# A change to a kernel

A Trainium2 kernel in raw Bass. Each change is traced through the code before it is run; then its result is given, and at the end why.

## The inputs

From the reference program:

~~~python
D_MODEL = 1024
BATCH = 1
SEQ = 512
DEPTH = 2
GRID_W = 64
CTX_LEN = 256
N_MOD = 6
LN_EPS = 1e-6
DEEPNORM_ALPHA = (2 * DEPTH) ** 0.25
DEEPNORM_BETA = (8 * DEPTH) ** -0.25
MLA_HEADS = 8
MLA_Q_RANK = 384
MLA_KV_RANK = 256
MLA_NOPE = 64
MLA_ROPE = 32
MLA_V = 64
MLA_SCALE = (MLA_NOPE + MLA_ROPE) ** -0.5
ROPE_BASE = 10000.0
ATTN_BLOCK = 128
GLA_HEADS = 4
GLA_DK = 64
GLA_DV = 128
GLA_GATE_RANK = 16
GLA_TAU = 16.0
GLA_CHUNK = 64
EV_WIDTHS = (MLA_Q_RANK, MLA_KV_RANK, MLA_ROPE,
             GLA_HEADS * GLA_DK, GLA_HEADS * GLA_DK, GLA_HEADS * GLA_DV, GLA_HEADS * GLA_DV,
             GLA_GATE_RANK, GLA_GATE_RANK)
EV_SPLITS = tuple(sum(EV_WIDTHS[:i + 1]) for i in range(len(EV_WIDTHS) - 1))
EV_IN = sum(EV_WIDTHS)
MIX_OUT = MLA_HEADS * MLA_V + GLA_HEADS * GLA_DV
RG_WIDTH = 1280
RG_BLOCKS = 10
RG_BW = RG_WIDTH // RG_BLOCKS
RG_CONV = 4
RG_CONV_LEFT = 2
RG_C = 8.0
PEER_HEADS = 8
PEER_NK = 128
PEER_N = PEER_NK * PEER_NK
PEER_TOPK = 16
~~~

The reference program's inputs, by name, type and shape:

~~~text
x: float32 [1, 512, 1024]
c: float32 [1, 1024]
ctx: float32 [1, 256, 1024]
c_ctx: float32 [1024]
mod_w: float32 [2, 1024, 6144]
mod_b: float32 [2, 6144]
ln_g: float32 [2, 2, 1024]
ln_b: float32 [2, 2, 1024]
ev_w_in: float32 [1, 1024, 2240]
ev_q_norm: float32 [1, 384]
ev_kv_norm: float32 [1, 256]
ev_w_uq: float32 [1, 384, 768]
ev_w_ukv: float32 [1, 256, 1024]
ev_gla_wa2: float32 [1, 2, 16, 256]
ev_gla_ba: float32 [1, 2, 256]
ev_gla_norm: float32 [1, 512]
ev_w_out: float32 [1, 1024, 1024]
od_w_in: float32 [1, 1024, 2560]
od_conv_w: float32 [1, 4, 1280]
od_conv_b: float32 [1, 1280]
od_gate_w: float32 [1, 2, 2, 10, 128, 128]
od_gate_b: float32 [1, 2, 2, 1280]
od_lambda: float32 [1, 2, 1280]
od_w_out: float32 [1, 1280, 1024]
peer_wq: float32 [2, 1024, 2048]
peer_k1: float32 [2, 128, 128]
peer_k2: float32 [2, 128, 128]
peer_u: float32 [2, 16384, 1024]
peer_v: float32 [2, 16384, 1024]
~~~

## The kernel

This version passes the check below. Parts that the changes do not touch are left out, as marked.

~~~python
from contextlib import ExitStack, contextmanager
from itertools import count
import itertools
import numpy as np
import concourse.bass as bass
from concourse import mybir
F32 = mybir.dt.float32
F16 = mybir.dt.float16
I32 = mybir.dt.int32
U32 = mybir.dt.uint32
ALU = mybir.AluOpType
ACT = mybir.ActivationFunctionType
AX = mybir.AxisListType
P = 128
D = 1024
KD = D // P
SEQ, CTX = 512, 256
TOK = CTX + SEQ
TILES = TOK // P
CTX_TILES = CTX // P
N_MOD = 6
# ... lines 22 to 24 left out
HALVES = ((0, 512), (512, 256))
HEADS, Q_RANK, KV_RANK, NOPE, ROPE, V_DIM = 8, 384, 256, 64, 32, 64
MLA_SCALE = (NOPE + ROPE) ** -0.5
GH, GDK, GDV, GRANK, TAU, CHUNK = 4, 64, 128, 16, 16.0, 64
CHUNKS = TOK // CHUNK
CTX_CHUNKS = CTX // CHUNK
C_Q, C_KV, C_GQ, C_GK, C_GG, C_MISC, N_PROJ = 0, 3, 5, 7, 9, 13, 14
GAF, GAB, KPE, KPE_SWAPPED = 0, 32, 64, 96
RG_W, RG_N, RG_CONV, RG_LEFT, RG_C = 1280, 10, 4, 2, 8.0
PH, PK, PTOP = 8, 128, 16
PCH = 128
STAGE = count()
@contextmanager
def signals(nc, *names):
    stage = next(STAGE)
    sems = [nc.alloc_semaphore(f"{n}_{stage}") for n in names]
    yield sems
    nc.clear_and_free_semaphores(sems)
    nc.all_engine_barrier()
# ... lines 44 to 59 left out
def modulation_vectors(nc, io, mods, ones, cond, H, ident):
    with ExitStack() as c:
        sb = lambda n, s: c.enter_context(nc.sbuf_tensor(n, s, F32))
# ... lines 63 to 65 left out
        with signals(nc, "cond_in", "bias_in", "silu_done", "prod", "added", "stored", "rows_in",
                     *[f"w_in{j}" for j in range(FIRST)]) as sems:
            cond_in, bias_in, silu_done, prod, added, stored, rows_in = sems[:7]
# ... lines 69 to 71 left out
                def _(sp):
                    sp.dma_start(cond[:, :, :], io["cond"]).then_inc(cond_in, 16)
                    for j in range(FIRST):
                        sp.dma_start(w[j][:, :, :], io["mod_w"][j].rearrange("p (k n) -> p k n", k=KD)).then_inc(w_in[j], 16)
                    sp.wait_ge(added, FIRST)
                    sp.dma_start(mods[:, 0:FIRST * D], rows[:, :]).then_inc(stored, 16)
                    sp.wait_ge(stored, 16)
# ... lines 79 to 100 left out
                def _(dve):
                    nc.vector.memset(ones[:, :], 1.0)
                    dve.wait_ge(bias_in, 16)
                    for j in range(FIRST):
                        dve.wait_ge(prod, j + 1)
                        piece = rows[:, j * 1024:j * 1024 + 1024]
                        nc.vector.tensor_tensor(piece, piece, pm[j][0:2, :], ALU.add).then_inc(added, 1)
def modulate_columns(nc, mods, H, hh, hl, ident, layer, shift, first_tile, tag):
    o_sh, o_sc = (layer * N_MOD + shift) * D, (layer * N_MOD + shift + 1) * D
    tiles = list(range(first_tile, TILES))
    with ExitStack() as c:
        vec = c.enter_context(nc.sbuf_tensor(f"{tag}_vec", [P, 4, D], F32))
# ... lines 113 to 118 left out
                def _(sp):
                    for v in range(2):
                        sp.dma_start(vec[:, 2 * v, :], row_to_all(mods[v, o_sh:o_sh + D], D)).then_inc(vec_in, 16)
                        sp.dma_start(vec[:, 2 * v + 1, :], row_to_all(mods[v, o_sc:o_sc + D], D)).then_inc(vec_in, 16)
# ... lines 123 to 142 left out
                def _(pe):
                    for i, t in enumerate(tiles):
                        pe.wait_ge(modulated, i + 1)
                        if i >= 2:
                            pe.wait_ge(low_done, i - 1)
                        for k in range(KD):
                            last = nc.tensor.transpose(pt[i % 2][:, k, :], tmp[i % 2][:, k * P:k * P + P], ident[:, :])
                        last.then_inc(turned, 1)
                @block.scalar
                def _(act):
                    for i, t in enumerate(tiles):
                        act.wait_ge(turned, i + 1)
                        nc.scalar.activation(hh[:, :, i * P:i * P + P], pt[i % 2][:, :, :], ACT.Copy).then_inc(high_done, 1)
def three_products(high, low, by_high, by_low):
    return (high, by_high), (high, by_low), (low, by_high)
def project_l0(nc, io, hh, hl, PT, V):
    with ExitStack() as c:
        sb = lambda n, s, d=F32: c.enter_context(nc.sbuf_tensor(n, s, d))
# ... lines 161 to 164 left out
        vh = sb("pvh", [P, KD, GH * GDV], F16)
        vl = sb("pvl", [P, KD, GH * GDV], F16)
# ... lines 167 to 169 left out
        with signals(nc, "wv_in", "wv_high", "wv_cut", "v_prod", "v_copied", "w_in0", "w_in1", "w_cut", "prod", "copied",
                     "pown") as (wv_in, wv_high, wv_cut, v_prod, v_copied, w_in0, w_in1, w_cut, prod, copied, pown):
            w_in = (w_in0, w_in1)
            with nc.Block() as block:
                @block.sync
                def _(sp):
                    with sp.Fori(0, N_PROJ // 2) as it:
                        for j in range(2):
                            sp.wait_ge(w_cut, it * 2 + (j + 1))
                            sp.dma_start(w[j][:, :, :], io["ev_w_in"][bass.ds(it * 2 + j, 1)].rearrange("o p (k m) -> p (o k) m", k=KD)).then_inc(w_in[j], 16)
# ... lines 180 to 215 left out
                def _(act):
                    act.sem_inc(copied, 2)
                    act.dma_start(wv[:, :, :], io["ev_w_v"]).then_inc(wv_in, 16)
                    with act.Fori(0, N_PROJ // 2) as it:
                        for j in range(2):
                            act.wait_ge(prod, it * 2 + (j + 3))
                            nc.scalar.activation(PT[:, bass.ds(it * 2 + j, 1), :].rearrange("p o t -> p (o t)"),
                                                 ps[j][:, 0:TOK], ACT.Copy).then_inc(copied, 1)
                @block.vector
                def _(dve):
                    dve.wait_ge(wv_in, 16)
                    nc.vector.tensor_copy(vh[:, :, :], wv[:, :, :]).then_inc(wv_high, 1)
                    dve.wait_ge(wv_high, 1)
                    nc.vector.tensor_tensor(vl[:, :, :], wv[:, :, :], vh[:, :, :], ALU.subtract).then_inc(wv_cut, 1)
# ... lines 230 to 236 stand in the diff
        g = sb("ln_gain", [P, 5])
        eps = sb("ln_eps", [P, 1])
# ... lines 239 to 247 stand in the diff
                    sp.dma_start(g[:, :], io["latent_gain"]).then_inc(ln_in, 16)
# ... lines 249 to 283 stand in the diff
    with ExitStack() as c:
        sb = lambda n, s: c.enter_context(nc.sbuf_tensor(n, s, F32))
        cs = sb("at_cs", [P, TOK])
# ... lines 287 to 305 left out
        with signals(nc, *names) as (cs_in, w_in0, w_in1, q_done, k_done, v_done, q_copied, k_copied, v_copied, roped, score, maxed,
# ... lines 307 to 309 left out
            with nc.Block() as block:
                @block.sync
                def _(sp):
                    sp.dma_start(w[0][:, :, :], io["ev_w_up"][0].rearrange("p (k m) -> p k m", k=5)).then_inc(w_in[0], 16)
                    sp.dma_start(cs[64:128, :], io["rope"]).then_inc(cs_in, 16)
                    for h in range(1, HEADS):
                        if h >= 2:
                            sp.wait_ge(v_done, h - 1)
                        sp.dma_start(w[h % 2][:, :, :], io["ev_w_up"][h].rearrange("p (k m) -> p k m", k=5)).then_inc(w_in[h % 2], 16)
# ... lines 319 to 379 left out
                def _(act):
# ... lines 381 to 387 left out
                    for n in range(STEPS + 1):
                        if n < STEPS:
# ... lines 390 to 392 left out
                            nc.scalar.activation(prob[n % 2][:, 0:keys(n)], A[n % 2][:, 0:keys(n)], ACT.Exp, scale=MLA_SCALE,
                                                 bias=small[:, n % 2, 1:2], accum_out=small[:, n % 2, 2:3]).then_inc(exped, 1)
# ... lines 395 to 437 left out
        sb = lambda n, s: c.enter_context(nc.sbuf_tensor(f"{n}{p}", s, F32))
# ... lines 439 to 480 left out
                def _(pool):
                    nc.gpsimd.memset(reset[:, :, :], 1.0).then_inc(reset_set, 1)
                    pool.wait_ge(reset_set, 1)
                    nc.gpsimd.memset(by_chunk(reset[:, 0, :])[:, :, 0:1], 0.0).then_inc(reset_set, 1)
                    nc.gpsimd.memset(by_chunk(reset[:, 1, :])[:, :, CHUNK - 1:CHUNK], 0.0).then_inc(reset_set, 1)
# ... lines 486 to 589 left out
                def _(act):
                    for d in range(2):
                        act.wait_ge(turned, d + 1)
                        nc.scalar.activation(kwr[:, d, 0:4, :], T[:, 0, :, :], ACT.Copy).then_inc(copied, 1)
                        nc.scalar.activation(kwr[:, d, 4:6, :], T[:, 1, 0:2, :], ACT.Copy).then_inc(copied, 1)
# ... lines 595 to 606 left out
def gla_outputs(nc, V, MIX, keep, p, g):
    with ExitStack() as c:
# ... lines 609 to 611 left out
        with signals(nc, "score", "kept", "out_done", "out_copied") as (score, kept, out_done, out_copied):
            with nc.Block() as block:
# ... lines 614 to 641 left out
                def _(dve):
                    for n in range(2 * TILES):
                        dve.wait_ge(score, n + 1)
                        if n >= 2:
                            dve.wait_ge(out_done, n - 1)
                        for d in range(2):
                            nc.vector.copy_predicated(sc[:, n % 2, d, :], keep[:, d, :], SC[n % 2][d][:, :]).then_inc(kept, 1)
                @block.scalar
                def _(act):
                    for n in range(2 * TILES):
# ... lines 652 to 666 stand in the diff
                    sp.dma_start(gain[:, :], io["gla_gain"]).then_inc(loaded, 16)
                    load_weight_rows(sp, io["ev_w_out"], early["w"], range(KD), early["w_in"])
                    load_norm_rows(sp, io, mods, early["vec"], range(4), early["vec_in"], 0, 0)
                    load_shift_rows(sp, mods, early["mvec"], early["mvec_in"], 0, 3)
                @block.tensor
# ... lines 672 to 689 stand in the diff
                    nc.vector.memset(eps[:, :], EPS).then_inc(eps_set, 1)
                    dve.wait_ge(loaded, 16)
                    dve.wait_ge(gated, 1)
# ... lines 693 to 703 stand in the diff
        g = {"qe": sb("g_qe", [P, 2, 2, TOK]),
             "qs": sb("g_qs", [P, 2, 2, TOK]),
             "ke": sb("g_ke", [P, 2, TOK]),
# ... lines 707 to 709 left out
             "S": sb("g_S", [P, 2, CHUNKS, GDV]),
# ... lines 711 to 715 left out
                def _(sp):
                    sp.dma_start(keep[:, :, :], io["gla_keep"]).then_inc(keep_in, 16)
                    sp.wait_ge(keep_in, 16)
                @block.gpsimd
                def _(pool):
                    nc.gpsimd.memset(g["qe"][:, :, :, :], 0.0)
                    nc.gpsimd.memset(g["sc"][:, :, :, :], 0.0)
                @block.vector
                def _(dve):
                    nc.vector.memset(g["qs"][:, :, :, :], 0.0)
# ... lines 726 to 742 left out
def project_and_norm(nc, io, mods, H, src, w_name, tiles, layer, which, tag, after=None, out=None, later=None, early={}):
    n = len(tiles)
    if after:
        hh, hl, ident, next_layer, shift, HS = after
        rows_of = lambda i: HS if HS is not None and i == n - 1 else tmp[i % 2]
    YB = 3
    nk = src.shape[1] if w_name else 0
    with ExitStack() as c:
        sb = lambda n, s: c.enter_context(nc.sbuf_tensor(f"{tag}_{n}", s, F32))
        vec = early.get("vec", [])
        late = range(len(vec), 4)
        vec = vec + [sb(f"vec{x}", [P, D]) for x in late]
# ... lines 755 to 759 left out
        mv = sb("mv", [P, YB, 4])
        eps = sb("eps", [P, 1])
        ps = [c.enter_context(nc.psum_tensor(f"{tag}_ps{j}", [P, D], F32)) for j in range(2)]
# ... lines 763 to 765 left out
            mw = [sb(f"mw{j}", [P, KD, 512]) for j in range(3)]
            mrows = c.enter_context(nc.sbuf_tensor(f"{tag}_mrows", [2, count * D], F32))
        if after:
# ... lines 769 to 777 stand in the diff
            with nc.Block() as block:
                @block.sync
                def _(sp):
                    if w_name:
                        load_weight_rows(sp, io[w_name], w, late_w, w_in)
                    load_norm_rows(sp, io, mods, vec, late, vec_in, layer, which)
                    if after and "mvec" not in early:
                        load_shift_rows(sp, mods, mvec, mvec_in, next_layer, shift)
                    if later:
                        o = first_vec * D
                        sp.dma_start(mrows[:, :], io["mod_b"][o:o + count * D].rearrange("(o n) -> o n", o=1).broadcast_to([2, count * D])).then_inc(mbias_in, 16)
# ... lines 789 to 794 left out
                        sp.dma_start(mods[:, o:o + count * D], mrows[:, :]).then_inc(mstored, 16)
# ... lines 796 to 853 left out
                def _(dve):
                    step = InOrder(dve, own)
                    nc.vector.memset(eps[:, :], EPS).then_inc(eps_set, 1)
                    dve.wait_ge(vec_in, 64)
                    def gather(i):
                        t, yi = tiles[i], y[i % YB]
                        if i >= YB:
                            dve.wait_ge(normed, i - YB + 1)
                        if w_name:
                            dve.wait_ge(prod, i + 1)
# ... lines 864 to 866 left out
                        nc.vector.tensor_tensor(yi[:, :], f, vec[1 if t < CTX_TILES else 0][:, :], ALU.mult).then_inc(read, 1)
                        dve.wait_ge(read, i + 1)
                        step(nc.vector.scalar_tensor_tensor(yi[:, :], H[:, t, :], ALPHA, yi[:, :], ALU.mult, ALU.add))
                        for h in range(2):
                            step.mark(nc.vector.bn_stats(stats[:, i % YB, h, :], yi[:, h * 512:h * 512 + 512]))
                        step.wait()
# ... lines 873 to 881 stand in the diff
                        dve.wait_ge(normed, i + 1)
                        if i == 0:
                            dve.wait_ge(mvec_in, 64)
                        if i >= 2:
                            dve.wait_ge(turned, i - 1)
                        nc.vector.scalar_tensor_tensor(rows_of(i)[:, :], mvec[:, 2 * v + 1, :], 1.0, H[:, t, :],
                                                       ALU.add, ALU.mult).then_inc(shifting, 1)
                        dve.wait_ge(shifting, i + 1)
                        nc.vector.tensor_tensor(rows_of(i)[:, :], rows_of(i)[:, :], mvec[:, 2 * v, :], ALU.add).then_inc(modulated, 1)
                    def low(i):
                        dve.wait_ge(high_done, i + 1)
                        nc.vector.tensor_tensor(hl[:, :, i * P:i * P + P], pt[i % 2][:, :, :], hh[:, :, i * P:i * P + P],
                                                ALU.subtract).then_inc(low_done, 1)
# ... lines 895 to 899 left out
                    for i in range(n + 3):
                        if i < n:
                            gather(i)
                        if 1 <= i <= n:
                            scale(i - 1)
                        if after and 2 <= i <= n + 1:
                            modulate(i - 2)
                        if after and i >= 3:
# ... lines 908 to 921 stand in the diff
    spans = [(a, min(512, TOK - c0 - a)) for a in range(0, TOK - c0, 512)]
    nt = TILES - first_tile
    with ExitStack() as c:
# ... lines 925 to 933 left out
        with signals(nc, "keys_in", "w_in0", "w_in1", "q_prod", "q_copied", "s_prod", "s_copied", "stored0", "stored1",
                     "w_cut", "pown") as (keys_in, w_in0, w_in1, q_prod, q_copied, s_prod, s_copied, stored0, stored1, w_cut, pown):
            w_in, stored = (w_in0, w_in1), (stored0, stored1)
# ... lines 937 to 939 left out
                def _(sp):
                    sp.dma_start(keys[:, :, :], io["peer_keys"][layer]).then_inc(keys_in, 16)
                    with sp.Fori(0, N // 2) as it:
                        for j in range(2):
                            sp.wait_ge(w_cut, it * 2 + (j + 1))
                            sp.dma_start(w[j][:, :, :], src[bass.ds(it * 2 + j, 1)].rearrange("o p (k m) -> p (o k) m", k=KD)).then_inc(w_in[j], 16)
# ... lines 946 to 1007 left out
def choose_and_activate(nc, io, ident, hh, hl, scores, gates, acts, chosen_rows, chosen_gates, layer, first_tile, sparse, full, HS, u_rows, dots):
# ... lines 1009 to 1025 left out
    SLOTS = PH * PTOP
# ... lines 1027 to 1036 left out
        sb = lambda n, s, d=F32: c.enter_context(nc.sbuf_tensor(f"ca_{n}{layer}", s, d))
# ... lines 1038 to 1119 left out
                def _(sp):
                    sp.dma_start(iota32[:, :], io["iota"]).then_inc(iota_in, 16)
                    for j in range(RING):
                        sp.dma_start(ur[j][:, :, :], u_src[j].rearrange("p (k n) -> p k n", k=KD)).then_inc(u_in[j], 16)
                    with sp.Fori(1, PCH // RING) as k:
                        for j in range(RING):
                            sp.wait_ge(u_cut[j], k * cut[j])
                            sp.dma_start(ur[j][:, :, :], u_src[bass.ds(k * RING + j, 1)].rearrange("o p (k n) -> p (o k) n", k=KD)).then_inc(u_in[j], 16)
# ... lines 1128 to 1370 left out
    GC = 4
    NG = PCH // GC
# ... lines 1373 to 1378 left out
        sb = lambda n, s, d=F32: c.enter_context(nc.sbuf_tensor(f"ex_{n}{layer}", s, d))
        vr = [sb(f"vr{b}", [P, D]) for b in range(GC)]
        gr = sb("gr", [P, NT // P, GC, P])
        ar = [sb(f"ar{b}", [P, NT]) for b in range(GC)]
        vh = [sb(f"vh{b}", [P, GC, D], F16) for b in range(2)]
        vl = [sb(f"vl{b}", [P, GC, D], F16) for b in range(2)]
# ... lines 1385 to 1471 left out
def combine_with_gathers(nc, io, gates, acts, chosen_rows, chosen_gates, HS, ACC, layer, first_tile, mods, early):
    c0 = first_tile * P
    NT = TOK - c0 - P
    GC = 4
    NG = PCH // GC
# ... lines 1477 to 1479 left out
    SLOTS = PH * PTOP // NG
    assert 2 * NP % BANKS == 0
    if NP == 10:
        weigh_at, low_at, dot_at, sum_at = (0, 0, 1, 1), (2, 2, 3, 3), (4, 4, 5, 5), (7, 8, 8, 9)
    else:
        weigh_at, low_at, dot_at, sum_at = (0, 0, 0, 0), (1, 1, 2, 2), (2, 2, 3, 3), (4, 4, 5, 5)
    by_tile = lambda x: x[:, :].rearrange("p (n t) -> p n t", t=P)
    with ExitStack() as c:
        sb = lambda n, s, d=F32: c.enter_context(nc.sbuf_tensor(f"ex_{n}{layer}", s, d))
        vr = [sb(f"vr{b}", [P, D]) for b in range(GC)]
        gr = sb("gr", [P, NT // P, GC, P])
        ar = [sb(f"ar{b}", [P, NT]) for b in range(GC)]
        vh = [sb(f"vh{b}", [P, GC, D], F16) for b in range(2)]
        vl = [sb(f"vl{b}", [P, GC, D], F16) for b in range(2)]
# ... lines 1494 to 1496 left out
        vg = [sb(f"vg{x}", [P, D]) for x in range(SLOTS)]
# ... lines 1498 to 1506 left out
        with signals(nc, *names) as sems:
# ... lines 1508 to 1512 left out
            with nc.Block() as block:
# ... lines 1514 to 1561 left out
                def _(act):
                    act.wait_ge(rows_ready, 1)
                    nc.scalar.activation(hp[:, :], HS[:, :], ACT.Copy).then_inc(rows_ready, 1)
                    def casts(g, q):
                        act.wait_ge(second_done, g * NP + NP)
                        for x in range(GC):
                            act.wait_ge(v_in[x], g * 16 + 16)
                            nc.scalar.activation(vh[q][:, x, :], vr[x][:, :], ACT.Copy).then_inc(v_high, 1)
                            act.wait_ge(weighed, g * GC + (x + 1 + GC))
                            nc.scalar.activation(wh[q][:, x, :], ar[x][:, :], ACT.Copy).then_inc(w_high, 1)
# ... lines 1572 to 1602 left out
                def _(dve):
# ... lines 1604 to 1665 left out
                    period(NG - 2, 0, True)
                    period(NG - 1, 1, False)
def combine_with_dots(nc, io, gates, acts, chosen_rows, chosen_gates, dots, ACC, layer, first_tile, mods, early):
    c0 = first_tile * P
    NT = TOK - c0 - P
    GC = 4
    NG = PCH // GC
    pieces = [(t, h) for t in range(first_tile, TILES - 1) for h in range(2)]
    NP = len(pieces)
# ... lines 1675 to 1685 stand in the diff
        vl = [sb(f"vl{b}", [P, GC, D], F16) for b in range(2)]
        wh = [sb(f"wh{b}", [P, GC, NT], F16) for b in range(2)]
        wl = [sb(f"wl{b}", [P, GC, NT], F16) for b in range(2)]
        vg = [sb(f"vg{x}", [P, D]) for x in range(SLOTS)]
        index = [sb(f"index{q}", [P, SLOTS], I32) for q in range(2)]
        share = [sb(f"share{q}", [P, SLOTS]) for q in range(2)]
        R = [c.enter_context(nc.psum_tensor(f"ex_R{b}{layer}", [P, 512], F32)) for b in range(BANKS)]
# ... lines 1693 to 1709 stand in the diff
                        for x in range(GC):
                            s = g * GC + x
# ... lines 1712 to 1718 stand in the diff
                    def gather(rows, ring, x, q, done):
                        pool.sem_inc(issuing, 1)
                        nc.gpsimd.indirect_dma_start(ring[x][:, :], None, rows,
                                                     bass.IndirectOffsetOnAxis(ap=index[q][:, x:x + 1], axis=0)).then_inc(done[x], 16)
# ... lines 1723 to 1729 stand in the diff
                            low(g + 1, 1 - q, x)
                        pool.wait_ge(index_set, g + 2)
# ... lines 1732 to 1738 stand in the diff
                    for x in range(SLOTS):
                        gather(v_rows, vg, x, 0, vg_in)
                    with pool.Fori(0, NG // 2 - 1) as it:
                        period(it * 2, 0)
                        period(it * 2 + 1, 1)
                    period(NG - 2, 0)
# ... lines 1745 to 1762 stand in the diff
                @block.tensor
                def _(pe):
# ... lines 1765 to 1771 stand in the diff
                                o = (t - first_tile) * P
                                for x in range(GC):
                                    for n, (lhs, rhs) in enumerate(three_products(wh, wl, vh, vl)):
# ... lines 1775 to 1778 left out
                def _(dve):
                    def weigh(g, x):
                        dve.wait_ge(g_in, g * 16 + 16)
                        dve.wait_ge(a_in[x], g * 16 + 16)
                        nc.vector.tensor_tensor(by_tile(ar[x]), by_tile(ar[x]), gr[:, :, x, :], ALU.mult).then_inc(weighed, 1)
                    def low_weight(g, q, x):
                        dve.wait_ge(second_done, g * NP + NP)
                        dve.wait_ge(w_high, g * GC + (x + 1))
                        nc.vector.tensor_tensor(wl[q][:, x, :], ar[x][:, :], wh[q][:, x, :], ALU.subtract).then_inc(w_cut, 1)
                    def set_index(g, q):
                        nc.vector.tensor_copy(index[q][:, :], chosen_rows[:, bass.ds(g * SLOTS, SLOTS)]).then_inc(index_set, 1)
# ... lines 1790 to 1836 left out
        sb = lambda n: c.enter_context(nc.sbuf_tensor(f"dr_{n}", [P, RG_N, 2], F32))
# ... lines 1838 to 1841 left out
                def _(sp):
                    sp.dma_start(lam[:, :, :], io["od_lambda"]).then_inc(lam_in, 16)
                @block.scalar
                def _(act):
                    step = InOrder(act, aown)
                    act.wait_ge(lam_in, 16)
                    step(nc.scalar.activation(x[:, :, :], lam[:, :, :], ACT.Abs))
                    nc.scalar.activation(x[:, :, :], x[:, :, :], ACT.Exp, scale=-1.0).then_inc(exped, 1)
# ... lines 1850 to 1868 left out
def rglru(nc, io, hh, hl, MIX, rates, early):
    ZC, ZX = RG_LEFT, RG_LEFT + CTX + (RG_CONV - 1 - RG_LEFT) + RG_LEFT
    ZN = ZX + SEQ + (RG_CONV - 1 - RG_LEFT)
    with ExitStack() as c:
        sb = lambda n, s: c.enter_context(nc.sbuf_tensor(f"rg_{n}", s, F32))
# ... lines 1874 to 1886 left out
        with signals(nc, "wp_in0", "wp_in1", "wg_in0", "wg_in1", "proj", "copied", "conv", "gate", "sig", "decayed",
# ... lines 1888 to 1901 left out
            with nc.Block() as block:
                @block.sync
                def _(sp):
                    def load(n, j, projections, gates):
                        at = lambda name: io[name][bass.ds(n, 1)]
                        if projections:
                            sp.dma_start(wp[j][:, :, :, :], at("od_w_in").rearrange("o p (b k m) -> p (o b) k m", b=2, k=KD)).then_inc(wp_in[j], 16)
                        if gates:
                            sp.dma_start(wg[j][:, :, :], at("od_gate_w").rearrange("o p (g m) -> p (o g) m", g=4)).then_inc(wg_in[j], 16)
# ... lines 1911 to 1921 left out
                def _(pool):
                    pool.sem_inc(wp_cut, 2)
                    with pool.Fori(0, RG_N // 2) as it:
                        for j in range(2):
                            for b in range(2):
                                pool.wait_ge(wp_high, it * 4 + (2 * j + b + 1))
                                ins = nc.gpsimd.tensor_tensor(pl[j][:, b], wp[j][:, b], ph[j][:, b], ALU.subtract)
                            ins.then_inc(wp_cut, 1)
# ... lines 1930 to 2059 left out
def peer(nc, io, mods, dram, H, HS, hh, hl, ident, layer, first_tile, sparse, full, after=None, out=None, later=None):
    scores, gates, acts = dram
    peer_scores(nc, io, hh, hl, scores, layer, first_tile)
    with ExitStack() as c:
# ... lines 2064 to 2069 left out
        vec = [c.enter_context(nc.sbuf_tensor(f"peer_vec{x}{layer}", [P, D], F32)) for x in range(2 if layer == 0 else 3)] + [HS]
        vec_in, = c.enter_context(signals(nc, "peer_vec_in"))
        early = {"vec": vec, "vec_in": vec_in}
# ... lines 2073 to 2079 left out
def build(nc, io, out):
    with ExitStack() as c:
        sb = lambda n, s: c.enter_context(nc.sbuf_tensor(n, s, F32))
        H = sb("H", [P, TILES, D])
        HS = sb("HS", [P, D])
        ident = sb("ident", [P, P])
        ones = sb("ones", [P, P])
        hh, hl = (c.enter_context(nc.sbuf_tensor(n, [P, KD, TOK], F16)) for n in ("hh", "hl"))
        mods = nc.dram_tensor("mods", [2, 2 * N_MOD * D], F32, kind="Internal").ap()
        scores = nc.dram_tensor("scores", [TILES, P, 2 * PH * P], F32, kind="Internal").ap()
        gates = nc.dram_tensor("gates", [TILES, P, P, P], F32, kind="Internal").ap()
        acts = nc.dram_tensor("acts", [PCH, P, TOK], F32, kind="Internal").ap()
        dram = (scores, gates, acts)
        cond = sb("cond", [P, KD, 2])
        modulation_vectors(nc, io, mods, ones, cond, H, ident)
        modulate_columns(nc, mods, H, hh, hl, ident, 0, 0, 0, "m0")
# ... lines 2096 to 2102 stand in the diff
                vec = [spent[:, v * D:(v + 1) * D] for v in range(4)]
                tmp = [spent[:, (4 + j) * D:(5 + j) * D] for j in range(2)]
# ... lines 2105 to 2111 stand in the diff
            with nc.sbuf_tensor("n1_w", [P, RG_N // 2, D], F32) as w1, signals(nc, *[f"n1_w_in{k}" for k in range(RG_N)]) as w_in:
                early = {"w": [w1[:, k, :] for k in range(RG_N // 2)], "w_in": w_in}
                with nc.sbuf_tensor("rates", [P, RG_N, 15], F32) as rates:
                    decay_rates(nc, io, rates)
                    rglru(nc, io, hh, hl, MIX, rates, early)
                project_and_norm(nc, io, mods, H, MIX, "od_w_out", list(range(CTX_TILES, TILES)), 1, 0, "n1", (hh, hl, ident, 1, 3, HS), early=early)
        peer(nc, io, mods, dram, H, HS, hh, hl, ident, 1, CTX_TILES, True, True, out=out)
# ... lines 2119 to 2165 left out
    arrays, io = {}, {}
# ... lines 2167 to 2169 left out
        io[name] = nc.dram_tensor("in_" + name, x.shape, mybir.dt.from_np(x.dtype), kind="ExternalInput").ap()
# ... lines 2171 to 2193 left out
~~~

## The check

Each version is built for the chip and then run in the instruction-level simulator with its race detector on. The run must end, and the outputs must be finite and agree with the reference within bounds. A version can fail by a data race, a semaphore race, a deadlock, NaN or inf, wrong values, a read of memory that it has not written, or a refusal by the build. The simulator fills memory that was never written with NaN and refuses most reads of bytes that still belong to an earlier tile.

## Change 1, to the kernel above

~~~diff
--- before.py
+++ after.py
@@ -230,7 +230,7 @@
                     for t in range(TILES):
                         dve.wait_ge(v_prod, t + 1)
                         nc.vector.tensor_copy(V[:, t, :], pv[t % 2][:, :]).then_inc(v_copied, 1)
-def latent_norms(nc, io, PT, ones):
+def latent_norms(nc, io, PT, ones, ident):
     with ExitStack() as c:
         sb = lambda n, s: c.enter_context(nc.sbuf_tensor(n, s, F32))
         sq = sb("ln_sq", [P, 5, TOK])
@@ -239,9 +239,12 @@
         r = sb("ln_r", [P, 2, TOK])
         cs = sb("ln_cs", [P, TOK])
         tmp = sb("ln_tmp", [P, TOK])
+        roots = sb("ln_roots", [P, 2 * TILES])
         ss = [c.enter_context(nc.psum_tensor(f"ln_ss{j}", [P, 1024], F32)) for j in range(2)]
-        with signals(nc, "ln_in", "squared", "summed", "rooted", "own", "eps_set") as (
-                ln_in, squared, summed, rooted, own, eps_set):
+        sums = [c.enter_context(nc.psum_tensor(f"ln_sums{j}", [P, TILES], F32)) for j in range(2)]
+        groups = ((0, 3), (3, 5))
+        with signals(nc, "ln_in", "squared", "summed", "rooted", "placed", "spread", "own", "eps_set") as (
+                ln_in, squared, summed, rooted, placed, spread, own, eps_set):
             with nc.Block() as block:
                 @block.sync
                 def _(sp):
@@ -249,35 +252,47 @@
                     sp.dma_start(cs[64:128, :], io["rope"]).then_inc(ln_in, 16)
                 @block.tensor
                 def _(pe):
-                    pe.wait_ge(squared, 1)
-                    for j, (k0, k1) in enumerate(((0, 3), (3, 5))):
-                        for a, n in HALVES:
+                    for j, (k0, k1) in enumerate(groups):
+                        pe.wait_ge(squared, j + 1)
+                        for t in range(TILES):
                             for k in range(k0, k1):
-                                last = nc.tensor.matmul(ss[j][:, a:a + n], ones[:, :], sq[:, k, a:a + n],
+                                last = nc.tensor.matmul(sums[j][:, t:t + 1], sq[:, k, t * P:t * P + P], ones[:, 0:1],
                                                         start=(k == k0), stop=(k == k1 - 1))
                         last.then_inc(summed, 1)
+                    for j in range(2):
+                        pe.wait_ge(placed, j + 1)
+                        for a, n in HALVES:
+                            last = nc.tensor.matmul(ss[j][:, a:a + n], ones[:, :], r[:, j, a:a + n], start=True, stop=True)
+                        last.then_inc(spread, 1)
                 @block.scalar
                 def _(act):
                     act.wait_ge(eps_set, 1)
                     for j, rank in enumerate((Q_RANK, KV_RANK)):
                         act.wait_ge(summed, j + 1)
-                        nc.scalar.activation(r[:, j, :], ss[j][:, 0:TOK], ACT.Sqrt, scale=1.0 / rank,
+                        nc.scalar.activation(roots[:, j * TILES:j * TILES + TILES], sums[j][:, :], ACT.Sqrt, scale=1.0 / rank,
                                              bias=eps[:, :]).then_inc(rooted, 1)
                 @block.vector
                 def _(dve):
                     step = InOrder(dve, own)
                     nc.vector.memset(eps[:, :], EPS).then_inc(eps_set, 1)
-                    nc.vector.tensor_tensor(sq[:, :, :], PT[:, 0:5, :], PT[:, 0:5, :], ALU.mult).then_inc(squared, 1)
+                    for k0, k1 in groups:
+                        nc.vector.tensor_tensor(sq[:, k0:k1, :], PT[:, k0:k1, :], PT[:, k0:k1, :], ALU.mult).then_inc(squared, 1)
                     dve.wait_ge(ln_in, 32)
                     pe_rows = PT[KPE:KPE + ROPE, C_MISC, :]
                     step.mark(nc.vector.tensor_tensor(tmp[64:96, :], PT[96:128, C_MISC, :], cs[96:128, :], ALU.mult))
                     step(nc.vector.tensor_tensor(pe_rows, pe_rows, cs[64:96, :], ALU.mult))
                     step(nc.vector.tensor_tensor(pe_rows, pe_rows, tmp[64:96, :], ALU.add))
-                    for j, (k0, k1) in enumerate(((0, 3), (3, 5))):
+                    for j in range(2):
+                        mine = roots[:, j * TILES:j * TILES + TILES]
                         dve.wait_ge(rooted, j + 1)
-                        step(nc.vector.reciprocal(r[:, j, :], r[:, j, :]))
+                        step(nc.vector.reciprocal(mine, mine))
+                        shape = [P, TILES, P]
+                        nc.vector.tensor_tensor(r[:, j, :].rearrange("p (t n) -> p t n", n=P), ident[:, :].unsqueeze(1).broadcast_to(shape),
+                                                mine.unsqueeze(2).broadcast_to(shape), ALU.mult).then_inc(placed, 1)
+                    for j, (k0, k1) in enumerate(groups):
+                        dve.wait_ge(spread, j + 1)
                         for k in range(k0, k1):
-                            nc.vector.scalar_tensor_tensor(PT[:, k, :], PT[:, k, :], g[:, k:k + 1], r[:, j, :],
+                            nc.vector.scalar_tensor_tensor(PT[:, k, :], PT[:, k, :], g[:, k:k + 1], ss[j][:, 0:TOK],
                                                            ALU.mult, ALU.mult)
 def attention(nc, io, PT, MIX, ident, halves):
     STEPS = HEADS * TILES
@@ -652,15 +667,17 @@
                         h, t = divmod(n, TILES)
                         act.wait_ge(out_done, n + 1)
                         nc.scalar.activation(MIX[:, 4 + 2 * p + h, t * P:t * P + P], O[n % 2][:, :], ACT.Copy).then_inc(out_copied, 1)
-def gla_norm_gate(nc, io, mods, PT, MIX, ones, early):
+def gla_norm_gate(nc, io, mods, PT, MIX, ones, ident, early):
     with ExitStack() as c:
         sb = lambda n, s: c.enter_context(nc.sbuf_tensor(n, s, F32))
         sq = sb("gn_sq", [P, GH, TOK])
         gain = sb("gn_gain", [P, GH])
         eps = sb("gn_eps", [P, 1])
         ss = [c.enter_context(nc.psum_tensor(f"gn_ss{h}", [P, 1024], F32)) for h in range(GH)]
-        with signals(nc, "loaded", "eps_set", "squared", "summed", "rooted", "gated", "weighed", "own") as (
-                loaded, eps_set, squared, summed, rooted, gated, weighed, own):
+        sums = ss[GH - 1][:, TOK:TOK + GH * TILES]
+        roots = sb("gn_roots", [P, GH * TILES])
+        with signals(nc, "loaded", "eps_set", "squared", "summed", "rooted", "gated", "weighed", "placed", "spread", "own") as (
+                loaded, eps_set, squared, summed, rooted, gated, weighed, placed, spread, own):
             with nc.Block() as block:
                 @block.sync
                 def _(sp):
@@ -672,18 +689,22 @@
                 def _(pe):
                     for h in range(GH):
                         pe.wait_ge(squared, h + 1)
+                        for t in range(TILES):
+                            last = nc.tensor.matmul(sums[:, h * TILES + t:h * TILES + t + 1], sq[:, h, t * P:t * P + P], ones[:, 0:1], start=True, stop=True)
+                    last.then_inc(summed, 1)
+                    for h in range(GH):
+                        pe.wait_ge(placed, h + 1)
                         for a, m in HALVES:
                             last = nc.tensor.matmul(ss[h][:, a:a + m], ones[:, :], sq[:, h, a:a + m], start=True, stop=True)
-                        last.then_inc(summed, 1)
+                        last.then_inc(spread, 1)
                 @block.scalar
                 def _(act):
                     for h in range(GH):
                         nc.scalar.activation(sq[:, h, :], MIX[:, 4 + h, :], ACT.Square).then_inc(squared, 1)
                     nc.scalar.activation(PT[:, C_GG:C_GG + GH, :], PT[:, C_GG:C_GG + GH, :], ACT.Silu).then_inc(gated, 1)
                     act.wait_ge(eps_set, 1)
-                    for h in range(GH):
-                        act.wait_ge(summed, h + 1)
-                        nc.scalar.activation(sq[:, h, :], ss[h][:, 0:TOK], ACT.Sqrt, scale=1.0 / GDV, bias=eps[:, :]).then_inc(rooted, 1)
+                    act.wait_ge(summed, 1)
+                    nc.scalar.activation(roots[:, :], sums, ACT.Sqrt, scale=1.0 / GDV, bias=eps[:, :]).then_inc(rooted, 1)
                 @block.vector
                 def _(dve):
                     step = InOrder(dve, own)
@@ -693,11 +714,16 @@
                     for h in range(GH):
                         nc.vector.scalar_tensor_tensor(PT[:, C_GG + h, :], MIX[:, 4 + h, :], gain[:, h:h + 1], PT[:, C_GG + h, :],
                                                        ALU.mult, ALU.mult).then_inc(weighed, 1)
+                    dve.wait_ge(rooted, 1)
+                    step(nc.vector.reciprocal(roots[:, :], roots[:, :]))
+                    shape = [P, TILES, P]
                     for h in range(GH):
-                        dve.wait_ge(rooted, h + 1)
-                        step(nc.vector.reciprocal(sq[:, h, :], sq[:, h, :]))
+                        nc.vector.tensor_tensor(sq[:, h, :].rearrange("p (t n) -> p t n", n=P), ident[:, :].unsqueeze(1).broadcast_to(shape),
+                                                roots[:, h * TILES:h * TILES + TILES].unsqueeze(2).broadcast_to(shape), ALU.mult).then_inc(placed, 1)
+                    for h in range(GH):
+                        dve.wait_ge(spread, h + 1)
                         dve.wait_ge(weighed, h + 1)
-                        nc.vector.tensor_tensor(MIX[:, 4 + h, :], PT[:, C_GG + h, :], sq[:, h, :], ALU.mult)
+                        nc.vector.tensor_tensor(MIX[:, 4 + h, :], PT[:, C_GG + h, :], ss[h][:, 0:TOK], ALU.mult)
 def gla(nc, io, mods, cond, HS, halves, PT, V, MIX, ident, ones):
     with ExitStack() as c:
         sb = lambda n, s, d=F32: c.enter_context(nc.sbuf_tensor(n, s, d))
@@ -769,9 +795,9 @@
             mvec = early["mvec"] if "mvec" in early else sb("mvec", [P, 4, D])
             tmp = early["tmp"] if "tmp" in early else [sb(f"tmp{j}", [P, D]) for j in range(2)]
             pt = [c.enter_context(nc.psum_tensor(f"{tag}_pt{j}", [P, KD, P], F32)) for j in range(2)]
-        with signals(nc, "mvec_in", "shifting", "modulated", "turned", "high_done", "low_done", "vec_in", "prod", "read", "var_done", "rooted", "eps_set", "scaled", "normed", "own", "pown", "stored",
+        with signals(nc, "mvec_in", "shifting", "modulated", "turned", "high_done", "low_done", "vec_in", "prod", "read", "var_done", "rooted", "eps_set", "normed", "own", "stored",
                      "mw_in0", "mw_in1", "mw_in2", "mbias_in", "mprod", "madded", "mstored", *[f"w_in{k}" for k in range(nk)]) as (
-                mvec_in, shifting, modulated, turned, high_done, low_done, vec_in, prod, read, var_done, rooted, eps_set, scaled, normed, own, pown, stored,
+                mvec_in, shifting, modulated, turned, high_done, low_done, vec_in, prod, read, var_done, rooted, eps_set, normed, own, stored,
                 mw_in0, mw_in1, mw_in2, mbias_in, mprod, madded, mstored, *w_in):
             mw_in = (mw_in0, mw_in1, mw_in2)
             vec_in, mvec_in, w_in = early.get("vec_in", vec_in), early.get("mvec_in", mvec_in), early.get("w_in", w_in)
@@ -873,9 +899,11 @@
                         nc.vector.bn_aggr(mv[:, i % YB, 0:2], stats[:, i % YB, :, :].rearrange("p h s -> p (h s)")).then_inc(var_done, 1)
                     def scale(i):
                         dve.wait_ge(rooted, i + 1)
-                        step(nc.vector.reciprocal(mv[:, i % YB, 3:4], mv[:, i % YB, 2:3]))
-                        nc.vector.tensor_scalar(y[i % YB][:, :], y[i % YB][:, :], mv[:, i % YB, 0:1], mv[:, i % YB, 3:4],
-                                                ALU.subtract, ALU.mult).then_inc(scaled, 1)
+                        nc.vector.reciprocal(mv[:, i % YB, 3:4], mv[:, i % YB, 2:3])
+                        step(nc.vector.scalar_tensor_tensor(y[i % YB][:, :], y[i % YB][:, :], mv[:, i % YB, 0:1], vec[2][:, :],
+                                                            ALU.subtract, ALU.mult))
+                        nc.vector.scalar_tensor_tensor(H[:, tiles[i], :], y[i % YB][:, :], mv[:, i % YB, 3:4], vec[3][:, :],
+                                                       ALU.mult, ALU.add).then_inc(normed, 1)
                     def modulate(i):
                         t = tiles[i]
                         v = 1 if t < CTX_TILES else 0
@@ -908,14 +936,6 @@
                             low(i - 3)
                         if later and i in (3, 4, 7, 8):
                             vector_sum((3, 4, 7, 8).index(i))
-                @block.gpsimd
-                def _(pool):
-                    step = InOrder(pool, pown)
-                    pool.wait_ge(vec_in, 64)
-                    for i, t in enumerate(tiles):
-                        pool.wait_ge(scaled, i + 1)
-                        step(nc.gpsimd.tensor_tensor(y[i % YB][:, :], y[i % YB][:, :], vec[2][:, :], ALU.mult))
-                        nc.gpsimd.tensor_tensor(H[:, t, :], y[i % YB][:, :], vec[3][:, :], ALU.add).then_inc(normed, 1)
 def peer_scores(nc, io, hh, hl, scores, layer, first_tile):
     N = 2 * PH
     c0 = first_tile * P
@@ -1675,11 +1695,11 @@
     BANKS = 6
     SLOTS = PH * PTOP // NG
     assert 2 * NP % BANKS == 0
-    weigh_at, low_at, sum_at = (0, 0, 0, 0), (1, 1, 2, 2), (2, 3, 4, 5)
+    weigh_at, low_at, sum_at = (0, 0, 0, 0), (0, 0, 1, 1), (2, 3, 4, 5)
     by_tile = lambda x: x[:, :].rearrange("p (n t) -> p n t", t=P)
     with ExitStack() as c:
         sb = lambda n, s, d=F32: c.enter_context(nc.sbuf_tensor(f"ex_{n}{layer}", s, d))
-        vr = [sb(f"vr{b}", [P, D]) for b in range(GC)]
+        vr = [[sb(f"vr{q}{b}", [P, D]) for b in range(GC)] for q in range(2)]
         gr = sb("gr", [P, NT // P, GC, P])
         ar = [sb(f"ar{b}", [P, NT]) for b in range(GC)]
         vh = [sb(f"vh{b}", [P, GC, D], F16) for b in range(2)]
@@ -1693,17 +1713,17 @@
         sum_ps = c.enter_context(nc.psum_tensor(f"ex_sum{layer}", [P, D], F32))
         names = ["second_done", "v_cut", "w_cut", "added", "cleared", "v_high", "w_high", "weighed",
                  "index_set", "gelu_done", "summed", "shared", "sum_copied", "issuing", "g_in"]
-        names += [f"{x}_in{b}" for x in ("v", "a", "vg") for b in range(GC)]
+        names += [f"{x}_in{b}" for x, n in (("a", GC), ("vg", GC), ("v", 2 * GC)) for b in range(n)]
         with signals(nc, *names) as sems:
             (second_done, v_cut, w_cut, added, cleared, v_high, w_high, weighed,
              index_set, gelu_done, summed, shared, sum_copied, issuing, g_in) = sems[:15]
-            v_in, a_in, vg_in = (sems[15 + GC * i:15 + GC * i + GC] for i in range(3))
+            a_in, vg_in, v_in = sems[15:15 + GC], sems[15 + GC:15 + 2 * GC], sems[15 + 2 * GC:]
             v_src = io["peer_v"][layer]
             v_rows = io[f"peer_v_rows{layer}"]
             with nc.Block() as block:
                 @block.sync
                 def _(sp):
-                    with sp.Fori(0, NG) as g:
+                    def load(g, q):
                         sp.wait_ge(weighed, g * GC + GC)
                         sp.dma_start(gr.rearrange("p n a t -> p n (a t)"),
                                      gates[first_tile:TILES - 1, :, bass.ds(g * GC, GC), :].rearrange("n b a t -> b n (a t)")).then_inc(g_in, 16)
@@ -1712,7 +1732,10 @@
                             sp.wait_ge(w_cut, s + 1)
                             sp.dma_start(ar[x][:, :], acts[bass.ds(s, 1), :, 0:NT].rearrange("o p t -> p (o t)")).then_inc(a_in[x], 16)
                             sp.wait_ge(v_cut, s + 1)
-                            sp.dma_start(vr[x][:, :], v_src[bass.ds(s, 1)].rearrange("o p d -> p (o d)")).then_inc(v_in[x], 16)
+                            sp.dma_start(vr[q][x][:, :], v_src[bass.ds(s, 1)].rearrange("o p d -> p (o d)")).then_inc(v_in[q * GC + x], 16)
+                    with sp.Fori(0, NG // 2) as it:
+                        load(it * 2, 0)
+                        load(it * 2 + 1, 1)
                     load_norm_rows(sp, io, mods, early["vec"], range(len(early["vec"])), early["vec_in"], layer, 1)
                 @block.gpsimd
                 def _(pool):
@@ -1723,7 +1746,7 @@
                     def low(g, q, x):
                         pool.wait_ge(v_high, g * GC + (x + 1))
                         pool.wait_ge(second_done, g * NP + NP)
-                        nc.gpsimd.tensor_tensor(vl[q][:, x, :], vr[x][:, :], vh[q][:, x, :], ALU.subtract).then_inc(v_cut, 1)
+                        nc.gpsimd.tensor_tensor(vl[q][:, x, :], vr[q][x][:, :], vh[q][:, x, :], ALU.subtract).then_inc(v_cut, 1)
                     def period(g, q):
                         pool.wait_ge(w_cut, g * GC + (2 * GC + 4))
                         for x in range(GC):
@@ -1732,7 +1755,7 @@
                         for x in range(SLOTS):
                             pool.wait_ge(summed, g * SLOTS + (x + 1))
                             gather(v_rows, vg, x, 1 - q, vg_in)
-                    pool.sem_inc(v_cut, 4)
+                    pool.sem_inc(v_cut, 2 * GC)
                     for x in range(GC):
                         low(0, 0, x)
                     pool.wait_ge(index_set, 1)
@@ -1745,18 +1768,22 @@
                 @block.scalar
                 def _(act):
                     nc.scalar.activation(dots[:, :], dots[:, :], ACT.Gelu).then_inc(gelu_done, 1)
-                    def casts(g, q):
+                    def casts(g, q, k):
                         act.wait_ge(second_done, g * NP + NP)
+                        def value(x):
+                            act.wait_ge(v_in[q * GC + x], k * 16 + 16)
+                            nc.scalar.activation(vh[q][:, x, :], vr[q][x][:, :], ACT.Copy).then_inc(v_high, 1)
+                        value(0)
                         for x in range(GC):
-                            act.wait_ge(v_in[x], g * 16 + 16)
-                            nc.scalar.activation(vh[q][:, x, :], vr[x][:, :], ACT.Copy).then_inc(v_high, 1)
                             act.wait_ge(weighed, g * GC + (x + 1 + GC))
                             nc.scalar.activation(wh[q][:, x, :], ar[x][:, :], ACT.Copy).then_inc(w_high, 1)
-                    casts(0, 0)
+                        for x in range(1, GC):
+                            value(x)
+                    casts(0, 0, 0)
                     with act.Fori(0, NG // 2 - 1) as it:
-                        casts(it * 2 + 1, 1)
-                        casts(it * 2 + 2, 0)
-                    casts(NG - 1, 1)
+                        casts(it * 2 + 1, 1, it)
+                        casts(it * 2 + 2, 0, it + 1)
+                    casts(NG - 1, 1, NG // 2 - 1)
                     act.wait_ge(summed, SLOTS * NG)
                     nc.scalar.activation(ACC[:, TILES - 1, :], sum_ps[:, :], ACT.Copy).then_inc(sum_copied, 1)
                     act.wait_ge(sum_copied, 1)
@@ -1765,7 +1792,7 @@
                     pe.sem_inc(second_done, 2 * NP)
                     with pe.Fori(0, NG // 2) as it:
                         for q in range(2):
-                            pe.wait_ge(v_cut, it * (2 * GC) + GC * (q + 1) + 4)
+                            pe.wait_ge(v_cut, it * (2 * GC) + GC * (q + 3))
                             pe.wait_ge(w_cut, it * (2 * GC) + GC * (q + 1) + 4)
                             for y, (t, h) in enumerate(pieces):
                                 pe.wait_ge(added, it * (2 * NP) + (NP * q + y + 1))
@@ -2096,7 +2123,7 @@
         with nc.sbuf_tensor("MIX", [P, KD, TOK], F32) as MIX:
             with nc.sbuf_tensor("PT", [P, N_PROJ, TOK], F32) as PT, nc.sbuf_tensor("V", [P, TILES, GH * GDV], F32) as V:
                 project_l0(nc, io, hh, hl, PT, V)
-                latent_norms(nc, io, PT, ones)
+                latent_norms(nc, io, PT, ones, ident)
                 attention(nc, io, PT, MIX, ident, (hh, hl))
                 gla(nc, io, mods, cond, HS, (hh, hl), PT, V, MIX, ident, ones)
                 spent = PT[:, 0:C_GG, :].rearrange("p n t -> p (n t)")
@@ -2105,7 +2132,7 @@
                 with nc.sbuf_tensor("n0_w", [P, KD, D], F32) as w0, nc.sbuf_tensor("n0_mvec", [P, 4, D], F32) as mvec, \
                         signals(nc, "n0_vec_in", "n0_mvec_in", *[f"n0_w_in{k}" for k in range(KD)]) as (vec_in, mvec_in, *w_in):
                     early = {"w": [w0[:, k, :] for k in range(KD)], "w_in": w_in, "vec": vec, "vec_in": vec_in, "mvec": mvec, "mvec_in": mvec_in, "tmp": tmp}
-                    gla_norm_gate(nc, io, mods, PT, MIX, ones, early)
+                    gla_norm_gate(nc, io, mods, PT, MIX, ones, ident, early)
                     project_and_norm(nc, io, mods, H, MIX, "ev_w_out", list(range(TILES)), 0, 0, "n0", (hh, hl, ident, 0, 3, HS), early=early)
         peer(nc, io, mods, dram, H, HS, hh, hl, ident, 0, 0, True, False, (hh, hl, ident, 1, 0, None), None, (cond, FIRST + 2 * BESIDE_DECAYS, 4))
         with nc.sbuf_tensor("MIX1", [P, RG_N, SEQ], F32) as MIX:
~~~

### Trace

1. Inventory, in diff order.
 - `latent_norms`: takes `ident`; adds `roots` [P,12] and two PSUM `sums` [P,6]; `squared` comes in two parts; `placed` and `spread` are new; `r` becomes diagonal blocks; the last product reads `ss`.
 - `gla_norm_gate`: same scheme, with `sums` inside `ss[3]` and `roots` [P,24].
 - `project_and_norm`: `scaled`, `pown` and the Pool block go; DVE writes H.
 - `combine_with_dots`: `low_at`, `vr` doubled, `v_in` of 8, `load(g, q)`, `v_cut` preset 8, `casts` reordered, PE threshold.
 - `build`: passes `ident`.

2. `latent_norms` values. `matmul(sums[j][:, t:t + 1], sq[:, k, t * P:t * P + P], ones[:, 0:1])` has K=128, M=128, N=1, so partition p gets the sum for token t*128+p. For j=0, k runs 0..2 with start at 0 and stop at 2; for j=1, k runs 3..4. Does a start at column t+1 spoil column t? It clears bits, not data, and group t is already complete. All 6 columns on 128 partitions are written before the Sqrt. `ident * mine` is a diagonal per tile, and `ones.T @ diag` puts r[n] on every partition. This matches the old `r[:, j, :]`. Both broadcast inputs have shape [128,6,128], as does the rearranged output.

3. `latent_norms` order. DVE raises `squared` to 1 then 2, PE waits 1 then 2. `summed` 1, 2 feed ACT; `rooted` 1, 2 feed DVE; `step(reciprocal)` completes before the product that reads `mine`. PE waits `placed` 1, 2 before reading `r`, and DVE waits `spread` 1, 2 before reading `ss`. PE's j=0 spread needs only work PE has already finished, so no cycle. `ident` was already consumed by the transposes in `modulate_columns`, so it is filled.

4. PSUM banks there: PE may write `sums[1]` while ACT reads `sums[0]`. Are these in one bank? Each `ss` takes 4 KiB, so two take 4 banks, and 2 more tensors make 6 of 8 if each starts its own bank. The raw allocator's rounding is not printed. In `gla_outputs`, ACT reads `O[n % 2]` for a 128-column result and DVE reads `SC[n % 2][d]` of 128 columns while PE moves to the other index; that ping-pong fits tensors that do not share a bank, though their allocation lines are left out. A residual doubt stays. DVE reading `ss[0]` against PE writing `ss[1]` uses banks two apart. The final instruction has one PSUM tensor input, the limit in the Trainium skill's PSUM page.

5. `gla_norm_gate`. `sums = ss[GH - 1][:, TOK:TOK + GH * TILES]` is columns 768..791 of 1024, in the second bank of `ss[3]`. Can the later write of columns 512..767 meet ACT's read of that bank? ACT reads after `summed` 1, raises `rooted`; DVE waits it, does the reciprocal, raises `placed` 1..4; PE writes `ss[3]` only after `placed` 4. Ordered. `sq` is overwritten by DVE after `rooted`, hence after all 24 matmuls read it. `roots` index h*6+t agrees on both sides.

6. Same function, tail. `spread` h+1 precedes the read of `ss[h]`, and `weighed` h+1 covers PT. MIX was read by ACT's Square, which precedes `squared`, `summed`, and so the final write. DVE waits `rooted` after its four `weighed` products; ACT's path to `rooted` needs `gated`, `eps_set` and `summed`, none behind that wait. No cycle.

7. `project_and_norm`, `scale(i)`. The removed block waited `vec_in` 64; DVE already has `dve.wait_ge(vec_in, 64)`. The result ((y - mean) * vec[2]) * rstd + vec[3] is the old one reassociated. Is the unmarked `reciprocal` visible to the second instruction? Between them stands a stepped `scalar_tensor_tensor`; its completion is waited on, and the Trainium skill's page on VectorE says one intervening DVE op or the semaphore removes the stale read. FIFO order puts the reciprocal before it. Similarly rglru's pool marks only the last of two subtractions.

8. Rings there: iteration 3 runs `gather(3)`, waiting `normed` 1; `scale(0)` ran in iteration 1. Iteration 5 waits 3, and `scale(2)` ran in iteration 3. Tail: `modulate(n-1)` in iteration n+1 waits `normed` n from `scale(n-1)` in iteration n. `mv` slot 3:4 is rewritten by `scale(3)`, after `gather(3)` waited on `normed` 1. `mv[:, .., 0:1]` comes through `var_done` and `rooted`. H is read in `gather(i)` before it is overwritten in `scale(i)`. `vec[2]` or `vec[3]` may be HS in `peer`; layer 1 has no `after`, layer 0 passes HS as None, so HS is not scratch there. That closes it.

9. `combine_with_dots`, layer 1: `assert 2 * NP % BANKS == 0` admits NP=6, not 10. NG=32, SLOTS=4, NT=384. Semaphores: 15+4+4+8=31; `a_in`=15..18, `vg_in`=19..22, `v_in`=23..30. Names agree with slices.

10. Ring `vr`. Load s waits `v_cut` >= s+1 with preset 8, so s=8 waits 9: low(0) done, the last reader of `vr[0][0]`. At s=127 it needs 128, so 120 lows, through 119=127-8. Correct. ACT's cast precedes each low through `v_high`. Thresholds of `v_in`: g=0, k=0: 16; g=15 (it=7), k=7: 128; g=31, k=15: 256; each is the (k+1)th load of that slot. A slot never has two loads in flight.

11. PE: `it * (2 * GC) + GC * (q + 3)`: g=0 wants 12=8+4; g=1 wants 16; g=31 wants 136=8+128. All exact. Pool's `low` order and ACT's `value` order are both x=0,1,2,3, so `v_high` counts still name the right tile. `w_high` order is unchanged.

12. Does the new ACT order deadlock? For g+1, `value(0)` needs low(g-1,0); weigh(g+1,3) needs the loads of v 0..2, which need low(g-1,2). Pool does those in period g-2, behind `w_cut` 4g+4, the weights of g-1, and needs ACT's values of g-1, not of g+1. `low_at` = (0,0,1,1) makes DVE wait for `second_done` (g+2)*6, PE done through g-1, whose adds DVE has finished; `w_high` needs only `weighed` and `value(0)`. At g=0 the presets cover everything. Where DVE's period orders weigh and low is left out, and whether either order serves is not traced here.

13. Space: `vr` grows 16 KiB. This function then holds 32+6+6+16+16+6+6+16=104 KiB; H, HS, ident, ones, hh, hl, vec add 65. An ACC of six rows would add 24, about 193 of roughly 208. Other peer buffers are left out, so the total cannot be formed exactly.

14. Weighing: every count and lifetime closes. The riskiest new access is ACT's read of `sums[0]` beside PE's write of `sums[1]`, closed only by one bank per tensor; in the rings, the `vr[q][x]` reload is closed by `sp.wait_ge(v_cut, s + 1)` with preset 8. The forecast is a pass, with the small remainder on bank placement and space.

Verdict before the run: it passes the check (chance of passing: 83 in 100).

### Result

The version passed the check. It also gave the right result on a Trainium2 chip.

## Why change 1 passed

A near version failed with a semaphore race:

~~~text
SemaphoreRace: SP (I-21936) increments semaphore 119:v_in3_27 from 16 to 32 and is not ordered after Activation (I-22153)'s wait for it >= 16, which can be met by SP (I-21860) (incremented it to 16) and also by this update: on hardware the wait may pass after either.
~~~

From that version to this one:

~~~diff
--- before.py
+++ after.py
@@ -1714,9 +1714,9 @@
         names = ["second_done", "v_cut", "w_cut", "added", "cleared", "v_high", "w_high", "weighed",
                  "index_set", "gelu_done", "summed", "shared", "sum_copied", "issuing", "g_in"]
-        names += [f"{x}_in{b}" for x in ("v", "a", "vg") for b in range(GC)]
+        names += [f"{x}_in{b}" for x, n in (("a", GC), ("vg", GC), ("v", 2 * GC)) for b in range(n)]
         with signals(nc, *names) as sems:
             (second_done, v_cut, w_cut, added, cleared, v_high, w_high, weighed,
              index_set, gelu_done, summed, shared, sum_copied, issuing, g_in) = sems[:15]
-            v_in, a_in, vg_in = (sems[15 + GC * i:15 + GC * i + GC] for i in range(3))
+            a_in, vg_in, v_in = sems[15:15 + GC], sems[15 + GC:15 + 2 * GC], sems[15 + 2 * GC:]
             v_src = io["peer_v"][layer]
             v_rows = io[f"peer_v_rows{layer}"]
@@ -1733,5 +1733,5 @@
                             sp.dma_start(ar[x][:, :], acts[bass.ds(s, 1), :, 0:NT].rearrange("o p t -> p (o t)")).then_inc(a_in[x], 16)
                             sp.wait_ge(v_cut, s + 1)
-                            sp.dma_start(vr[q][x][:, :], v_src[bass.ds(s, 1)].rearrange("o p d -> p (o d)")).then_inc(v_in[x], 16)
+                            sp.dma_start(vr[q][x][:, :], v_src[bass.ds(s, 1)].rearrange("o p d -> p (o d)")).then_inc(v_in[q * GC + x], 16)
                     with sp.Fori(0, NG // 2) as it:
                         load(it * 2, 0)
@@ -1769,8 +1769,8 @@
                 def _(act):
                     nc.scalar.activation(dots[:, :], dots[:, :], ACT.Gelu).then_inc(gelu_done, 1)
-                    def casts(g, q):
+                    def casts(g, q, k):
                         act.wait_ge(second_done, g * NP + NP)
                         def value(x):
-                            act.wait_ge(v_in[x], g * 16 + 16)
+                            act.wait_ge(v_in[q * GC + x], k * 16 + 16)
                             nc.scalar.activation(vh[q][:, x, :], vr[q][x][:, :], ACT.Copy).then_inc(v_high, 1)
                         value(0)
@@ -1780,9 +1780,9 @@
                         for x in range(1, GC):
                             value(x)
-                    casts(0, 0)
+                    casts(0, 0, 0)
                     with act.Fori(0, NG // 2 - 1) as it:
-                        casts(it * 2 + 1, 1)
-                        casts(it * 2 + 2, 0)
-                    casts(NG - 1, 1)
+                        casts(it * 2 + 1, 1, it)
+                        casts(it * 2 + 2, 0, it + 1)
+                    casts(NG - 1, 1, NG // 2 - 1)
                     act.wait_ge(summed, SLOTS * NG)
                     nc.scalar.activation(ACC[:, TILES - 1, :], sum_ps[:, :], ACT.Copy).then_inc(sum_copied, 1)
~~~

The easiest place to break was the completion count of the doubled `vr` ring. `pool.sem_inc(v_cut, 2 * GC)` lets `load(1, 1)` pass `sp.wait_ge(v_cut, s + 1)` before any `low` of group 0. So the loads of `vr[0][3]` and `vr[1][3]` can be in flight together.

The near version put both on `v_in[x]`. Its message shows this on `v_in3`: SP raises it from 16 to 32, unordered with Activation's wait for 16, likely `value(3)` of `casts(0, 0)`. The second load, s=7, also waits on `w_cut` at 8. That only implies `w_high` 4, and the new order in `casts` issues `value(3)` after all four `w_high` increments.

The passing version gives each slot its own semaphore, `v_in[q * GC + x]`, waited at `k * 16 + 16`. The next load on that semaphore needs a `v_cut` that implies the slot's previous `low`, which follows the cast and its wait.

Before the change, one buffer per x and a preset of 4 gave that order. The rule comes from the message. The Trainium skill's DMA page agrees: one semaphore per in-flight slot, because a later load's engine completions can fill an earlier load's count.

The trace in hindsight. The forecast was right. Step 10 decided it, with step 9's count of eight `v_in` names: the thresholds 16, 128 and 256 and "A slot never has two loads in flight" recount correctly.

Step 12 is false in "`w_high` needs only `weighed` and `value(0)`": `casts` also opens with `act.wait_ge(second_done, g * NP + NP)`, at g+1 the same (g+2)*6 as `low_weight`, so the conclusion survives.

Step 4 left bank placement to unprinted allocator behaviour, and step 14 repeats it as "closed only by one bank per tensor". Step 12 left open whether "either order serves" (it does not: `low_weight` waits for a `w_high` that ACT raises only after the `weigh` of that x, so that `weigh` must come first), and step 13 could not form the space total. The result settles that the build fits, no deadlock occurs and no bank conflict is reported; the chip run gave right values.

To carry over. When a DMA ring gains buffers and its free-slot preset grows, check that each slot has its own completion semaphore, counted in loads of that slot, and that its next increment is ordered after the consumer's previous wait or after the increments which that wait counted.
